# A change to a kernel

A Trainium2 kernel in raw Bass. Each change is traced through the code before it is run; then its result is given, and at the end why.

## The inputs

From the reference program:

~~~python
D_MODEL = 1024
BATCH = 1
SEQ = 512
DEPTH = 2
EPS = 1e-6
RWKV_HEADS = 8
RWKV_HEAD_DIM = 64
RWKV_DIM = RWKV_HEADS * RWKV_HEAD_DIM
DECAY_LORA = 64
AAA_LORA = 64
GATE_LORA = 160
RWKV_IN = 3 * RWKV_DIM + DECAY_LORA + AAA_LORA + GATE_LORA
GN_EPS = 64e-5
MLA_HEADS = 4
MLA_NOPE = 64
MLA_ROPE = 32
MLA_QK = MLA_NOPE + MLA_ROPE
MLA_V = 64
MLA_DIM = MLA_HEADS * MLA_V
Q_LORA = 192
KV_LORA = 128
MLA_IN = Q_LORA + KV_LORA + MLA_ROPE
ROPE_THETA = 10000.0
Q_BLOCK = 128
GMLP_GROUPS = 4
GMLP_GROUP_DIM = 64
GMLP_DIM = GMLP_GROUPS * GMLP_GROUP_DIM
CHUNK = 128
GMLP_IN = 2 * GMLP_DIM
N_IN = RWKV_IN + MLA_IN + GMLP_IN
D_MIX = RWKV_DIM + MLA_DIM + GMLP_DIM
MEM_TOKENS = 256
MEM_HEADS = 4
MEM_HEAD_DIM = 64
MEM_DIM = MEM_HEADS * MEM_HEAD_DIM
N_GROUPS = 4
EXPERTS_PER_GROUP = 8
N_EXPERTS = N_GROUPS * EXPERTS_PER_GROUP
TOP_K = 2
D_EXPERT = 512
MOE_BLOCK = 128
kernel_name = 'hybrid_rwkv7_mla_gmlp_memxattn_hmoe'
~~~

The reference program's inputs, by name, type and shape:

~~~text
x: float32 [1, 512, 1024]
mem: float32 [1, 256, 1024]
positions: int32 [1, 512]
norm_mix_g: float32 [2, 1024]
w_in: float32 [2, 1024, 2688]
shift_mu: float32 [2, 1824]
rwkv_w0: float32 [2, 512]
rwkv_w_up: float32 [2, 64, 512]
rwkv_a0: float32 [2, 512]
rwkv_a_up: float32 [2, 64, 512]
rwkv_g_up: float32 [2, 160, 512]
rwkv_k_k: float32 [2, 512]
rwkv_k_a: float32 [2, 512]
rwkv_r_k: float32 [2, 8, 64]
rwkv_ln_g: float32 [2, 512]
rwkv_ln_b: float32 [2, 512]
mla_q_norm_g: float32 [2, 192]
mla_w_uq: float32 [2, 192, 384]
mla_kv_norm_g: float32 [2, 128]
mla_w_ukv: float32 [2, 128, 512]
mla_q_g: float32 [2, 96]
mla_k_g: float32 [2, 96]
gmlp_v_norm_g: float32 [2, 256]
gmlp_ws: float32 [2, 4, 128, 128]
gmlp_b: float32 [2, 4, 128]
w_out: float32 [2, 1024, 1024]
mem_norm_g: float32 [1024]
mem_w_kv: float32 [1024, 512]
mem_k_g: float32 [64]
norm_mem_g: float32 [2, 1024]
mem_w_q: float32 [2, 1024, 256]
mem_q_g: float32 [2, 64]
mem_w_o: float32 [2, 256, 1024]
norm_ffn_g: float32 [2, 1024]
moe_w_group: float32 [2, 1024, 4]
moe_b_group: float32 [2, 4]
moe_w_expert: float32 [2, 1024, 32]
moe_b_expert: float32 [2, 32]
moe_w1: float32 [2, 32, 1024, 512]
moe_w3: float32 [2, 32, 1024, 512]
moe_w2: float32 [2, 32, 512, 1024]
~~~

## The kernel

This version passes the check below. Parts that the changes do not touch are left out, as marked.

~~~python
import numpy as np
import concourse.bass as bass
from concourse import mybir
from contextlib import ExitStack
F32 = mybir.dt.float32
I32 = mybir.dt.int32
BF16 = mybir.dt.bfloat16
ALU = mybir.AluOpType
ACT = mybir.ActivationFunctionType
AX = mybir.AxisListType.X
P = 128
DEPTH, SEQ, D = 2, 512, 1024
NT = SEQ // P
# ... lines 14 to 19 left out
NG, NE, EPG = 4, 32, 8
DE = 512
HM = DE // P
# ... lines 23 to 53 left out
def build(nc, xT_d, memT_d, pos_d, inv_d, colp_d, memcol_d, w_in_d, lora_d, gup_d, gup2_d, wuq_d, wukv_d, wsT_d,
          gb_d, w_out_d, wkv_d, wm_d, wr_d, br_d, we_d, out_d):
    ctx = ExitStack()
    with ctx:
# ... lines 58 to 62 left out
        def diagonal_blocks(mat):
            step = 32 * P + 32
            return bass.AP(mat.tensor, 0, [[step, P], [P, 32], [1, 32]])
        def diagonal_halves(mat, R, m0, m1):
            return mat[m0:m1, R, R].rearrange("m i j -> i m j")
        def sb(name, shape, dt=F32):
            return ctx.enter_context(nc.sbuf_tensor(name, shape, dt))
# ... lines 70 to 94 left out
        s_yo = [ctx.enter_context(nc.semaphore(f"rows_written{u}")) for u in range(2)]
# ... lines 96 to 99 left out
        B = [ctx.enter_context(nc.psum_tensor(f"bank{i}", [P, 512], F32)) for i in range(8)]
# ... lines 101 to 103 left out
        arena = sb("arena", [P, 10880])
# ... lines 105 to 110 left out
        before = sb("before", [P, P])
# ... lines 112 to 255 left out
        def combine_gather(eng, rows):
            for i in range(NT):
                for k in range(2):
                    eng.indirect_dma_start(out=yg[k][i], out_offset=None, in_=rows,
                                           in_offset=bass.IndirectOffsetOnAxis(ap=slots_i[k][:, i:i + 1],
# ... lines 261 to 507 left out
        for layer in range(DEPTH):
# ... lines 509 to 1297 left out
            b_flip = B[0:4]
# ... lines 1299 to 1337 left out
            with nc.Block() as block:
# ... lines 1339 to 1363 left out
                def _(eng):
# ... lines 1365 to 1406 left out
                    for h in range(HEADS):
# ... lines 1408 to 1411 left out
                        flip_qk(q_sb, h, b_flip[h])
# ... lines 1413 to 1427 left out
                    for h in range(HEADS):
                        eng.wait_ge(s_qc, h + 1)
                        flip_qk(k_sb, h, b_flip[h])
# ... lines 1431 to 1456 left out
                def _(eng):
# ... lines 1458 to 1505 left out
                    for z in range(HEADS):
                        flipped_out(z, b_flip[z])
# ... lines 1508 to 1511 left out
                    for z in range(HEADS, 2 * HEADS):
                        flipped_out(z, b_flip[z - HEADS])
# ... lines 1514 to 1640 left out
            def expert_row(e):
                return bass.ds(e + layer * NE, 1)
# ... lines 1643 to 1755 left out
            sg = [arena[:, 7168 + 256 * u:7424 + 256 * u].rearrange("p (m s) -> p m s", m=HM) for u in range(2)]
            hid = [arena[:, 7680 + 256 * u:7936 + 256 * u].rearrange("p (m s) -> p m s", m=HM) for u in range(2)]
            ysb = [arena[:, 8192 + 512 * u:8704 + 512 * u] for u in range(2)]
# ... lines 1759 to 1765 left out
            rankm = arena[:, 10512:10656].rearrange("p (e i) -> p e i", i=NT)
            rank = arena[:, 10656:10784].rearrange("p (i n) -> p i n", i=NT)
# ... lines 1768 to 1780 left out
            s_rk, s_ct, s_s0 = sem("ranks"), sem("counts"), sem("selection_of_half")
            s_ed, s_ee = sem("expert_difference"), sem("expert_ratio")
            s_sel, s_g, s_ua = sem("selection"), sem("gathered"), sem("up_half_done")
            s_tk, s_mu, s_hr, s_th = sem("tokens_ready"), sem("up_done"), sem("up_copied"), sem("up_flipped")
            s_sg, s_hd, s_dn, s_ys = sem("silu_done"), sem("hidden_ready"), sem("down_done"), sem("rows_ready")
# ... lines 1786 to 1789 left out
            s_h2, s_h3 = sem("token_parts_2"), sem("token_parts_3")
            s_yx = sem("extra_rows_written")
            yo_done = 16 * (NE // 2) * layer
# ... lines 1793 to 1844 left out
            def pe_down(u, bank, slot):
                for m in range(HM):
                    for half in range(2):
                        last = nc.tensor.matmul(bank[CAP * half:CAP * half + CAP, :], hid[u][:, m, :],
                                                down_w(slot, m, half), start=m == 0, stop=m == HM - 1)
                return last
            def up_half(bank, half):
                return bank[:, :].rearrange("p (m a s) -> p m a s", m=HM, a=2)[:, :, half, :]
            ys_halves = ys_d.rearrange("r (a n) -> (r a) n", a=2)
            def store_valid(eng, u, e):
                eng.indirect_dma_start(out=ys_halves[0:2 * NE * CAP, :],
                                       out_offset=bass.IndirectOffsetOnAxis(ap=row_places[:, e:e + 1], axis=0),
                                       in_=ysb[u], in_offset=None, bounds_check=2 * NE * CAP - 1,
                                       oob_is_err=False).then_inc(s_yo[u], 16)
            def store_extra(eng):
                for half in range(2):
                    eng.dma_start(ys_d[NE * CAP:NE * CAP + CAP, 512 * half:512 * half + 512],
                                  ysb[0][CAP * half:CAP * half + CAP, :]).then_inc(s_yx, 16)
            def select(eng, z, ranks, i0=0, i1=NT):
                shape = [P, i1 - i0, GE, CAP]
                return eng.tensor_tensor(selg[z][:, i0:i1, :].rearrange("p i (e s) -> p i e s", e=GE),
                                         slot_iota[:, 0:CAP].unsqueeze(1).unsqueeze(1).to_broadcast(shape),
                                         ranks[:, :, i0:i1].rearrange("p e i -> p i e").unsqueeze(3).to_broadcast(shape),
                                         ALU.is_equal)
            def select_first(eng, i0, i1):
                shape = [P, i1 - i0, 2, CAP]
                return eng.tensor_tensor(sel_first[:, i0:i1, :].rearrange("p i (e s) -> p i e s", e=2),
                                         slot_iota[:, 0:CAP].unsqueeze(1).unsqueeze(1).to_broadcast(shape),
                                         rankm[:, 0:2, i0:i1].rearrange("p e i -> p i e").unsqueeze(3)
                                         .to_broadcast(shape), ALU.is_equal)
            GROUPS = NE // GE
            b_up, b_flip, b_down, b_gather = B[0:2], B[2:4], B[4:6], B[6:8]
            def with_gain(eng, z, k0, n, c0, w, bank):
                gain = colp[:, COLS["g_ffn"] + k0:COLS["g_ffn"] + k0 + n]
                return eng.tensor_tensor(xgg[z][:, k0:k0 + n, c0:c0 + w],
                                         bank[:, 0:n * w].rearrange("p (k s) -> p k s", k=n),
                                         gain.unsqueeze(2).to_broadcast([P, n, w]), ALU.mult)
            def group_width(g):
                return CAP if isinstance(g, int) and g == GROUPS else GS
            with nc.Block() as block:
                @block.sync
                def _(eng):
# ... lines 1887 to 1900 left out
                    eng.wait_ge(s_ht, 2 * NT)
                    eng.wait_ge(s_sq, 2 * KD)
                    eng.dma_start(x_flat, third_up[1]).then_inc(s_x2, 16)
                    def turn(g, u, ups, downs, start=None, last=False, up_e=None, down_e=None):
                        z, x = u % 2, 1 - u % 2
                        up_e = GE * g + (u + 3) if up_e is None else up_e
                        down_e = GE * g + (u + 2) if down_e is None else down_e
                        if ups and start != 1:
                            if start is None or start > 1:
                                eng.wait_ge(s_ua, GE * g + (u + 2))
                                load_unit(eng, x, 0, up_e, s_e[3 * x])
                            eng.wait_ge(s_mu, GE * g + (u + 2))
                            load_unit(eng, x, 1, up_e, s_e[3 * x + 1])
                        if downs:
                            eng.wait_ge(s_dn, GE * g + (u + 1))
                            load_unit(eng, z, 2, down_e, s_e[3 * z + 2])
                        if last and u == GE - 2 and layer < DEPTH - 1:
                            eng.wait_ge(s_ua, NE)
                            load_w_in(eng, slice(layer + 1, layer + 2), (3,))
                    eng.wait_ge(s_ua, 1)
                    load_unit(eng, 0, 0, 4, s_e[0])
                    eng.wait_ge(s_mu, 1)
                    load_unit(eng, 0, 1, 4, s_e[1])
                    eng.wait_ge(s_ua, 2)
                    load_unit(eng, 1, 0, 3, s_e[3])
                    for u in range(GE):
                        turn(0, u, True, True, u)
                    with eng.Fori(1, GROUPS - 1) as g:
                        for u in range(GE):
                            turn(g, u, True, True)
                    if FINAL:
                        turn(GROUPS - 1, 0, True, True)
                        eng.wait_ge(s_ml, 1)
                        e0 = eng.value_load(more_e[:, 0:1], min_val=0, max_val=NE - 1)
                        turn(GROUPS - 1, 1, True, True, up_e=e0)
                        turn(GROUPS - 1, 2, False, True, down_e=e0)
                        eng.wait_ge(s_ys, NE + 3)
                        store_extra(eng)
                        eng.wait_ge(s_yx, 32)
                    else:
                        for u in range(GE):
                            turn(GROUPS - 1, u, u < GE - 3, u < GE - 2, last=True)
                    eng.wait_ge(s_mu, 3)
                    eng.dma_start(x_flat, xs_d).then_inc(s_xb, 16)
                    eng.wait_ge(s_xb, 16)
                    for z in range(2):
                        eng.wait_ge(s_yo[z], 16 * (NE // 2) * (layer + 1))
                @block.gpsimd
                def _(eng):
                    eng.wait_ge(s_wm, 16)
                    eng.tensor_tensor(wmq, wmq, colp[:, COLS["g_mem"]:COLS["g_mem"] + KD].unsqueeze(2)
                                      .to_broadcast([P, KD, 2 * P]), ALU.mult).then_inc(s_wq, 1)
                    eng.tensor_tensor(wr[:, :, :], wr[:, :, :], colp[:, COLS["g_ffn"]:COLS["g_ffn"] + KD].unsqueeze(2)
                                      .to_broadcast([P, KD, NG + NE]), ALU.mult).then_inc(s_wq, 1)
                    def token_rest(z):
                        eng.wait_ge(s_h1, z + 1)
                        if z >= 2:
                            eng.wait_ge(s_h3, z - 1)
# ... lines 1959 to 1964 stand in the diff
                            token_rest(z + 1)
                        cols = slice(512 * (z % 2), 512 * (z % 2) + 512)
                        eng.wait_ge(s_h2, z + 1)
                        eng.wait_ge(s_hx, z + 1)
                        eng.tensor_tensor(parts[2][:, z // 2, cols], rest[z % 2], parts[1][:, z // 2, cols],
                                          ALU.subtract).then_inc(s_h3, 1)
                    eng.wait_ge(s_rp, 1)
                    for e in range(NE):
                        eng.wait_ge(s_ys, e + 3)
                        store_valid(eng, e % 2, e)
                @block.tensor
                def _(eng):
                    for z in range(2):
                        eng.wait_ge(s_wo[z], 16)
                    for c in range(KD):
                        if c >= 4:
                            eng.wait_ge(s_or, c - 3)
                        for k in range(KD):
                            last = nc.tensor.matmul(B[c % 4][:, :], w_out[:, k, c * P:(c + 1) * P], hT[:, k, :],
                                                    start=k == 0, stop=k == KD - 1)
                        last.then_inc(s_o, 1)
                    eng.wait_ge(s_wq, 1)
                    query(eng, 0, 0, KD).then_inc(s_q0, 1)
                    query(eng, 1, 0, 3)
                    query_sums(eng, 0)
                    scores_x(eng, 0)
                    query(eng, 1, 3, KD).then_inc(s_q0, 1)
                    keep_busy(B[6], 3, P)
                    query_sums(eng, 1)
                    flip_x(eng, 0)
                    scores_x(eng, 1)
                    flip_x(eng, 1)
                    keep_busy(B[6], 4, P)
                    pv_x(eng, 0)
                    keep_busy(B[7], 6, P)
                    flip_x(eng, 2)
                    keep_busy(B[7], 4, P)
                    flip_x(eng, 3)
                    keep_busy(B[7], 4, P)
                    pv_x(eng, 1)
                    keep_busy(B[4], 2, P)
                    eng.wait_ge(s_xo, 2)
                    eng.wait_ge(s_wq, 2)
                    for c in range(KD + 2):
                        if c < KD:
                            if c >= 4:
                                eng.wait_ge(s_or, KD + c - 3)
                            for k in range(2):
                                last = nc.tensor.matmul(B[c % 4][:, :], wmo[:, k, c * P:(c + 1) * P], oX[:, k, :],
                                                        start=k == 0, stop=k == 1)
                            last.then_inc(s_o, 1)
                        if c >= 2:
                            eng.wait_ge(s_or, KD + c - 1)
                            last = nc.tensor.matmul(B[6][0:36, :], wr[:, c - 2, :], xT[:, c - 2, :], start=c == 2,
                                                    stop=c == KD + 1)
                    last.then_inc(s_lt, 1)
                    norm_mean(eng, nrm_acc)
# ... lines 2022 to 2039 left out
                    def gather_part(z, part, w):
                        for k in (2 * part, 2 * part + 1):
                            last = pe_gather_k(z, k, w * (k % 2), w, 0, b_gather[part % 2])
                        last.then_inc(s_g, 1)
                    def up(g, z, u, half):
                        w = u % 2
                        third = isinstance(g, int) and g == 0 and u == 2
                        if third:
                            eng.wait_ge((s_x1, s_x2)[half], (48, 16)[half])
                        elif w == 0 and not (isinstance(g, int) and g == 0):
                            eng.wait_ge(s_e[half], 32 * g + 16 * (u // 2))
                        else:
                            eng.wait_ge(s_e[3 * w + half], 32 * g + 16 * (u // 2 + 1))
                        pe_up_half(w, xgg[z][:, :, CAP * u:CAP * u + CAP], half, b_up[w], third).then_inc(
                            (s_ua, s_mu)[half], 1)
                    def flip(g, u):
                        eng.wait_ge(s_hr, GE * g + (u + 1))
                        pe_flip(b_flip[u % 2], hr[u % 2]).then_inc(s_th, 1)
                    def gather(g, z, u):
                        if u == 0:
                            eng.wait_ge(s_sel, g + 3)
                        eng.wait_ge(s_tk, GE * g + (u + 3))
                        gather_part(1 - z, u, group_width(g + 1))
                    def down(g, u):
                        w = u % 2
                        eng.wait_ge(s_e[3 * w + 2], 32 * g + 16 * (u // 2 + 1))
                        eng.wait_ge(s_ys, GE * g + (u + 1))
                        eng.wait_ge(s_hd, GE * g + (u + 1))
                        pe_down(w, b_down[w], w).then_inc(s_dn, 1)
                    def turn(g, z, u, more, ahead):
                        last = u == GE - 1
                        if ahead:
                            if last:
                                eng.wait_ge(s_tk, GE * g + (GE + 2))
                            up(*((g + 1, 1 - z, 0) if last else (g, z, u + 1)), 0)
                        if more and last:
                            gather(g, z, u)
                        flip(g, u)
                        if ahead:
                            if last:
                                eng.wait_ge(s_tk, GE * g + 2 * GE)
                            up(*((g + 1, 1 - z, 0) if last else (g, z, u + 1)), 1)
                        if more and not last:
                            gather(g, z, u)
                        down(g, u)
                    keep_busy(B[7], 1, 4 * P)
                    eng.wait_ge(s_htc, 2 * NT)
                    eng.wait_ge(s_s0, 1)
                    for k in range(4):
                        pe_gather_first(k, b_gather[0], 0, 2)
                        if k == 0:
                            eng.wait_ge(s_sel, 1)
                        last = pe_gather_first(k, b_gather[0], 2, NT)
                    last.then_inc(s_g, 1)
                    for k in range(4, KD):
                        last = pe_gather_first(k, b_gather[1], 0, NT)
                    last.then_inc(s_g, 1)
                    for i in range(NT):
                        last = nc.tensor.matmul(B[2][:, 0:NE], ones[:, :], M[:, i, :], start=i == 0,
                                                stop=i == NT - 1)
                    last.then_inc(s_ct, 1)
                    eng.wait_ge(s_tk, 1)
                    up(0, 0, 0, 0)
# ... lines 2103 to 2111 stand in the diff
                        for k in range(4 * part, 4 * part + 4):
                            last = pe_gather_k(0, k, P * (k % 4), P, P, b_gather[part])
# ... lines 2114 to 2122 stand in the diff
                    down(0, 1)
                    for u in range(2, GE):
                        turn(0, 0, u, True, True)
                    for u in range(GE):
                        turn(1, 1, u, True, True)
                    with eng.Fori(1, GROUPS // 2 - 1) as gg:
                        for z in range(2):
                            for u in range(GE):
                                turn(2 * gg + z, z, u, True, True)
                    for z in range(2):
                        for u in range(GE):
                            turn(GROUPS - 2 + z, z, u, FINAL or z == 0, FINAL or z == 0 or u < GE - 1)
                    if FINAL:
                        turn(GROUPS, 0, 0, False, False)
                @block.scalar
                def _(eng):
                    norm_squares(eng, 1, nrm_sq, 0, None, ACT.Sqrt)
                    eng.wait_ge(s_q0, 1)
                    eng.activation(qx_sq[:, 0, :], B[4][:, :], ACT.Square).then_inc(s_q1, 1)
                    query_root(eng, 0)
                    exp_x(eng, 0, 0, 4)
                    exp_x(eng, 1, 0, 2)
                    eng.wait_ge(s_q0, 2)
                    eng.activation(qx_sq[:, 1, :], B[5][:, :], ACT.Square).then_inc(s_q1, 1)
                    exp_x(eng, 1, 2, 4)
                    query_root(eng, 1)
                    eng.activation(small[:, 628:629], epsc[:, 2:3], ACT.Exp)
                    copy_x(eng, 0)
                    copy_x(eng, 1)
                    exp_x(eng, 2, 0, 4)
                    exp_x(eng, 3, 0, 4)
                    out_x(eng, 0)
                    copy_x(eng, 2)
                    copy_x(eng, 3)
                    out_x(eng, 1)
                    norm_squares(eng, 2, nrm_sq, KD, ACT.Sqrt, None)
                    eng.wait_ge(s_lt, 1)
                    eng.activation(lgT, B[6][0:36, :], ACT.Copy).then_inc(s_ltc, 1)
                    norm_root(eng)
                    eng.wait_ge(s_rr, NT + 1)
                    for z in range(2 * NT):
                        eng.wait_ge(s_ht, z + 1)
                        eng.activation(h_whole[z // 2][:, 512 * (z % 2):512 * (z % 2) + 512], b_turn[z % 4][:, :],
                                       ACT.Copy, scale=rs4[:, z // 2:z // 2 + 1]).then_inc(s_htc, 1)
                    def first_parts(z0, z1):
                        for z in range(z0, z1):
                            cols = slice(512 * (z % 2), 512 * (z % 2) + 512)
                            eng.activation(parts[0][:, z // 2, cols], h_whole[z // 2][:, cols],
                                           ACT.Copy).then_inc(s_h1, 1)
                    eng.wait_ge(s_htc, 2 * NT)
                    first_parts(0, 2)
                    eng.wait_ge(s_gd, 1)
                    eng.activation(eg, eg, ACT.Exp).then_inc(s_ge2, 1)
                    eng.wait_ge(s_ed, 1)
                    eng.activation(ratio, ratio, ACT.Exp).then_inc(s_ee, 1)
                    first_parts(2, 2 * NT)
                    for z in range(2 * NT):
                        eng.wait_ge(s_hx, z + 1)
# ... lines 2181 to 2186 left out
                    def turn(g, u, ahead):
                        w = u % 2
                        eng.wait_ge(s_th, GE * g + (u + 1))
                        eng.activation(sg[w], up_half(b_flip[w], 0), ACT.Silu).then_inc(s_sg, 1)
                        if ahead:
                            up_out(g, u + 1)
                    eng.activation(small[:, 628:629], epsc[:, 2:3], ACT.Silu)
                    up_out(0, 0)
                    with eng.Fori(0, GROUPS - 1) as g:
                        for u in range(GE):
                            turn(g, u, True)
                    for u in range(GE):
                        turn(GROUPS - 1, u, FINAL or u < GE - 1)
                    if FINAL:
                        turn(GROUPS, 0, False)
                @block.vector
                def _(eng):
                    v = vch.on(eng)
                    def add_out(first):
                        for c in range(KD):
                            eng.wait_ge(s_o, first + c + 1)
                            eng.tensor_tensor(xT[:, c, :], xT[:, c, :], B[c % 4][:, :], ALU.add).then_inc(s_or, 1)
                            if c:
                                norm_add(eng, 1 + first // KD, c - 1, nrm_sq, nrm_acc)
                        norm_add(eng, 1 + first // KD, KD - 1, nrm_sq, nrm_acc)
                    add_out(0)
                    query_out(eng, 0)
                    query_factors(eng, 0)
                    max_x(eng, v, 0)
                    max_x(eng, v, 1)
                    norm_x(eng, v, 0)
                    query_out(eng, 1)
                    query_factors(eng, 1)
                    norm_x(eng, v, 1)
                    max_x(eng, v, 2)
                    max_x(eng, v, 3)
                    norm_x(eng, v, 2)
                    norm_x(eng, v, 3)
                    add_out(KD)
                    norm_factors(eng)
                    eng.wait_ge(s_lg, 1)
                    eng.wait_ge(s_rr, NT + 1)
                    v(eng.tensor_tensor(lg, B[7][:, 0:144].rearrange("p (i n) -> p i n", i=NT), bc(rs4, 36), ALU.mult))
                    v(eng.tensor_tensor(lg, lg, row(brb[:, :], 36), ALU.add))
                    def first_max(src, n, best, out, t):
                        v(eng.tensor_reduce(best, src, AX, ALU.max))
                        v(eng.tensor_tensor(out, src, bc(best, n), ALU.is_ge))
                        v(eng.scalar_tensor_tensor(out=t, in0=out, scalar=-1000.0, in1=row(slot_iota[:, 0:n], n),
                                                   op0=ALU.mult, op1=ALU.add))
                        v(eng.tensor_reduce(idx, t, AX, ALU.min))
                        v(eng.tensor_tensor(out, t, bc(idx, n), ALU.is_equal))
                    first_max(lg[:, :, 0:NG], NG, gmax, goh, gt)
                    v(eng.tensor_tensor(eg, lg[:, :, 0:NG], bc(gmax, NG), ALU.subtract))
                    eng.sem_inc(s_gd, 1)
                    v(eng.tensor_scalar(gt, goh, BIG, -BIG, ALU.mult, ALU.add))
                    v(eng.tensor_tensor(em.rearrange("p i (g n) -> p i g n", g=NG),
                                        lg[:, :, NG:NG + NE].rearrange("p i (g n) -> p i g n", g=NG),
                                        gt.unsqueeze(3).to_broadcast([P, NT, NG, EPG]), ALU.add))
                    first_max(em, NE, m1, oh1, tmp)
                    v(eng.scalar_tensor_tensor(out=em, in0=oh1, scalar=-2 * BIG, in1=em, op0=ALU.mult, op1=ALU.add))
                    first_max(em, NE, m2, oh2, tmp)
                    v(eng.tensor_tensor(M, oh1, oh2, ALU.add))
                    eng.sem_inc(s_rt2, 1)
                    v(eng.tensor_tensor(ratio, m2, m1, ALU.subtract))
                    eng.sem_inc(s_ed, 1)
                    v(eng.tensor_scalar(tmp, M, 1e5, -1e5, ALU.mult, ALU.add))
                    eng.wait_ge(s_rk, 1)
                    v(eng.tensor_tensor(rankm[:, 0:NE, :].rearrange("p e i -> p i e"),
# ... lines 2255 to 2260 stand in the diff
                    v(eng.tensor_reduce(gsum, eg, AX, ALU.add))
                    eng.wait_ge(s_ee, 1)
# ... lines 2263 to 2278 stand in the diff
                    place = small[:, 160:192]
                    v(eng.tensor_scalar(place, B[2][:, 0:NE], epsc[:, 6:7], float(-ROW_NONE), ALU.is_gt, ALU.mult))
                    eng.sem_inc(s_ys, 2)
                    v(eng.scalar_tensor_tensor(out=place, in0=slot0[:, :], scalar=2.0, in1=place, op0=ALU.mult,
                                               op1=ALU.add))
                    v(eng.tensor_scalar(place, place, epsc[:, 7:8], None, ALU.add))
                    eng.tensor_copy(row_places[:, :], place).then_inc(s_rp, 1)
                    eng.wait_ge(s_rp, 1)
                    v(eng.tensor_tensor(gates, oh1, bc(gate1, NE), ALU.mult))
                    v(eng.tensor_tensor(tmp, oh2, bc(gate2, NE), ALU.mult))
                    v(eng.tensor_tensor(gates, gates, tmp, ALU.add))
                    v(eng.memset(more_x, 0.0))
                    for b in range(1, SEQ // CAP):
                        v(eng.scalar_tensor_tensor(out=more_x, in0=more_c, scalar=float(b * CAP), in1=more_x,
                                                   op0=ALU.is_gt, op1=ALU.add))
                    v(eng.tensor_tensor_scan(more_cum, scan_keep[0:1, 1:1 + NE], more_x, 0.0, ALU.mult, ALU.add))
                    v(eng.tensor_copy(more_n, more_cum[:, NE - 1:NE]))
                    v(eng.tensor_tensor(more_t, slot_iota[0:1, 0:MORE].unsqueeze(2).to_broadcast([1, MORE, NE]),
                                        more_cum.unsqueeze(1).to_broadcast([1, MORE, NE]), ALU.is_ge))
                    v(eng.tensor_reduce(more_f, more_t, AX, ALU.add))
                    v(eng.tensor_scalar(more_f, more_f, float(NE - 1), None, ALU.min))
                    v(eng.tensor_copy(more_e, more_f))
                    v(eng.tensor_tensor(more_t, more_t, more_x.unsqueeze(1).to_broadcast([1, MORE, NE]), ALU.mult))
                    v(eng.tensor_reduce(more_s, more_t, AX, ALU.add))
                    v(eng.scalar_tensor_tensor(out=more_f, in0=more_s, scalar=-1.0, in1=slot_iota[0:1, 1:1 + MORE],
                                               op0=ALU.mult, op1=ALU.add))
# ... lines 2305 to 2311 stand in the diff
                        b0 = eng.value_load(more_b[:, 0:1], min_val=1, max_val=SEQ // CAP - 1)
                        first = rankm[:, NE, :]
                        v(eng.tensor_scalar(first, rankm[:, bass.ds(e0, 1), :].rearrange("p a i -> p (a i)"),
                                            slot_iota[:, bass.ds(b0 * CAP, 1)], None, ALU.subtract))
                        v(eng.tensor_scalar(inside, first, 0.0, None, ALU.is_ge))
                        v(eng.scalar_tensor_tensor(out=inside, in0=first, scalar=float(CAP), in1=inside,
                                                   op0=ALU.is_lt, op1=ALU.mult))
                        v(eng.tensor_scalar(row33, first, float(NE * CAP), None, ALU.add))
                    for k, (oh, gate) in enumerate(((oh1, gate1), (oh2, gate2))):
                        v(eng.tensor_tensor(tmp, rank, oh, ALU.mult))
                        v(eng.tensor_reduce(slot, tmp, AX, ALU.add))
                        v(eng.tensor_scalar(idx, slot, float(CAP), None, ALU.is_lt))
                        if FINAL:
                            v(eng.tensor_tensor(extra, oh[:, :, bass.ds(e0, 1)].rearrange("p i a -> p (i a)"), inside,
                                                ALU.mult))
                            v(eng.tensor_tensor(idx, idx, extra, ALU.add))
                        v(eng.tensor_tensor(gate, gate, idx, ALU.mult))
                        v(eng.tensor_tensor(tmp, oh, row(slot0[:, :], NE), ALU.mult))
                        v(eng.tensor_reduce(idx, tmp, AX, ALU.add))
                        v(eng.scalar_tensor_tensor(out=slot, in0=slot, scalar=float(CAP - 1), in1=idx,
                                                   op0=ALU.min, op1=ALU.add))
                        if FINAL:
                            v(eng.tensor_tensor(idx, row33, slot, ALU.subtract))
# ... lines 2335 to 2365 stand in the diff
                    with eng.Fori(1, GROUPS // 2 - 1) as gg:
                        for z in range(2):
                            for u in range(GE):
                                turn(2 * gg + z, z, u, True, True)
                    for z in range(2):
                        for u in range(GE):
                            turn(GROUPS - 2 + z, z, u, FINAL or z == 0, FINAL and z == 0)
                    if FINAL:
                        turn(GROUPS, 0, 0, False, False)
            o_sem = {x: sem("more_" + x) for x in ("w", "sel", "g", "xr", "tx", "xg", "up", "hr", "th", "sg", "hid",
                                                   "dn", "ys", "sp", "spt", "spc", "add")}
            n_more = nc.values_load(more_n, min_val=0, max_val=MORE - 1)
            with nc.If(n_more > (1 if FINAL else 0)):
                with nc.Fori(1 if FINAL else 0, n_more) as j:
                    e = nc.values_load(smalli[0:1, bass.ds(16 + j, 1)], min_val=0, max_val=NE - 1)
                    b = nc.values_load(smalli[0:1, bass.ds(32 + j, 1)], min_val=1, max_val=SEQ // CAP - 1)
                    with nc.Block() as block:
                        @block.sync
                        def _(eng):
                            for j in range(3):
                                load_unit(eng, None, j, e, o_sem["w"])
                            eng.wait_ge(o_sem["w"], 48)
                        @block.tensor
                        def _(eng):
                            eng.wait_ge(o_sem["sel"], 1)
                            pe_gather0().then_inc(o_sem["g"], 1)
                            eng.wait_ge(o_sem["xr"], 1)
                            pe_flip(B[2], xr0).then_inc(o_sem["tx"], 1)
                            eng.wait_ge(o_sem["w"], 48)
                            eng.wait_ge(o_sem["xg"], 1)
                            pe_up0().then_inc(o_sem["up"], 1)
                            eng.wait_ge(o_sem["hr"], 1)
                            pe_flip(B[4], hr[0]).then_inc(o_sem["th"], 1)
                            eng.wait_ge(o_sem["hid"], 1)
                            pe_down(0, B[5], None).then_inc(o_sem["dn"], 1)
                            eng.wait_ge(o_sem["sp"], 1)
                            pe_flip(B[1], hr[1]).then_inc(o_sem["spt"], 1)
                            eng.wait_ge(o_sem["spc"], 1)
                            eng.wait_ge(o_sem["ys"], 1)
                            for k in range(KD):
                                rows = slice(CAP * (k // 4), CAP * (k // 4) + CAP)
                                nc.tensor.matmul(B[k][:, :], ysb[0][rows, (k % 4) * P:(k % 4 + 1) * P],
                                                 spread[rows, :], start=True,
                                                 stop=True).then_inc(o_sem["add"], 1)
                        @block.scalar
                        def _(eng):
                            eng.wait_ge(o_sem["g"], 1)
                            eng.activation(xr0, B[0][:, :], ACT.Copy).then_inc(o_sem["xr"], 1)
                            eng.wait_ge(o_sem["up"], 1)
                            eng.activation(hr[0], B[3][:, :], ACT.Copy).then_inc(o_sem["hr"], 1)
                            eng.wait_ge(o_sem["th"], 1)
                            eng.activation(sg[0], up_half(B[4], 0), ACT.Silu).then_inc(o_sem["sg"], 1)
                            eng.wait_ge(o_sem["spt"], 1)
                            eng.activation(spread, B[1][:, :], ACT.Copy).then_inc(o_sem["spc"], 1)
                        @block.vector
                        def _(eng):
                            eng.tensor_tensor(
                                sel0,
                                slot_iota[:, bass.ds(b * CAP, CAP)].unsqueeze(1).to_broadcast([P, NT, CAP]),
                                rankm[:, bass.ds(e, 1), :].rearrange("p a i -> p (a i)").unsqueeze(2)
                                .to_broadcast([P, NT, CAP]), ALU.is_equal).then_inc(o_sem["sel"], 1)
                            eng.wait_ge(o_sem["sel"], 1)
                            for half in range(2):
                                last = eng.tensor_tensor(
                                    hr[1].rearrange("p (i a s) -> p i a s", i=NT, a=2)[:, :, half, :], sel0,
                                    gates[:, :, bass.ds(e, 1)].to_broadcast([P, NT, CAP]), ALU.mult)
# ... lines 2432 to 2438 left out
                            eng.wait_ge(o_sem["sg"], 1)
                            eng.tensor_tensor(hid[0], sg[0], up_half(B[4], 1), ALU.mult).then_inc(o_sem["hid"], 1)
                            eng.wait_ge(o_sem["dn"], 1)
                            eng.tensor_copy(ysb[0], B[5][:, :]).then_inc(o_sem["ys"], 1)
# ... lines 2443 to 2476 left out
def pack(inputs):
    c = np.ascontiguousarray
    L = DEPTH
# ... lines 2480 to 2509 left out
    up = np.stack([rows(i[f"moe_w{j}"].reshape(L * NE, D, DE)).reshape(L * NE, P, 2, 2048) for j in (1, 3)], 3)
    down = rows(i["moe_w2"].reshape(L * NE, DE, D))
    we = np.concatenate([up.reshape(L * NE, P, 2, 4096), down[:, :, None]], 2)
# ... lines 2513 to 2540 left out
~~~

## The check

Each version is built for the chip and then run in the instruction-level simulator with its race detector on. The run must end, and the outputs must be finite and agree with the reference within bounds. A version can fail by a data race, a semaphore race, a deadlock, NaN or inf, wrong values, a read of memory that it has not written, or a refusal by the build. The simulator fills memory that was never written with NaN and refuses most reads of bytes that still belong to an earlier tile.

## Change 1, to the kernel above

~~~diff
--- before.py
+++ after.py
@@ -1959,6 +1959,7 @@
                         eng.tensor_tensor(rest[z % 2], h_whole[z // 2][:, 512 * (z % 2):512 * (z % 2) + 512],
                                           parts[0][:, z // 2, 512 * (z % 2):512 * (z % 2) + 512],
                                           ALU.subtract).then_inc(s_hx, 1)
+                    eng.wait_ge(s_sel, 1)
                     token_rest(0)
                     for z in range(2 * NT):
                         if z < 2 * NT - 1:
@@ -2103,9 +2104,11 @@
                     eng.wait_ge(s_tk, 2)
                     up(0, 0, 0, 1)
                     up(0, 0, 1, 0)
-                    up(0, 0, 1, 1)
                     eng.wait_ge(s_ys, 2)
                     flip(0, 0)
+                    up(0, 0, 1, 1)
+                    down(0, 0)
+                    flip(0, 1)
                     eng.wait_ge(s_h3, 2 * NT)
                     eng.wait_ge(s_sel, 2)
                     for part in range(2):
@@ -2114,9 +2117,7 @@
                         last.then_inc(s_g, 1)
                     eng.wait_ge(s_tk, 3)
                     up(0, 0, 2, 0)
-                    down(0, 0)
                     gather(0, 0, 0)
-                    flip(0, 1)
                     eng.wait_ge(s_tk, 4)
                     up(0, 0, 2, 1)
                     gather(0, 0, 1)
@@ -2255,6 +2256,15 @@
                                         B[1][:, 0:128].rearrange("p (i n) -> p i n", i=NT), tmp, ALU.add))
                     select_first(eng, 0, 2).then_inc(s_s0, 1)
                     select_first(eng, 2, NT).then_inc(s_sel, 1)
+                    def gather_out(n, z, part, w):
+                        eng.wait_ge(s_g, n)
+                        with_gain(eng, z, 2 * part, 2, 0, w, b_gather[part % 2]).then_inc(s_tk, 1)
+                    def gather_first(pair):
+                        for part in range(2):
+                            eng.wait_ge(s_g, 2 * pair + part + 1)
+                            with_gain(eng, 0, 4 * part, 4, P * pair, P, b_gather[part]).then_inc(s_tk, 1)
+                    v(eng.tensor_copy(rank, B[1][:, 0:128].rearrange("p (i n) -> p i n", i=NT)))
+                    gather_first(0)
                     select(eng, 0, rankm[:, 0:GE, :]).then_inc(s_sel, 1)
                     select(eng, 1, rankm[:, GE:2 * GE, :]).then_inc(s_sel, 1)
                     eng.wait_ge(s_ge2, 1)
@@ -2263,16 +2273,7 @@
                     v(eng.scalar_tensor_tensor(out=gate1, in0=ratio, scalar=1.0, in1=gsum, op0=ALU.add, op1=ALU.mult))
                     v(eng.reciprocal(gate1, gate1))
                     v(eng.tensor_tensor(gate2, gate1, ratio, ALU.mult))
-                    v(eng.tensor_copy(rank, B[1][:, 0:128].rearrange("p (i n) -> p i n", i=NT)))
                     v(eng.memset(rankm[:, NE:NE + GE, :], -1e5))
-                    def gather_out(n, z, part, w):
-                        eng.wait_ge(s_g, n)
-                        with_gain(eng, z, 2 * part, 2, 0, w, b_gather[part % 2]).then_inc(s_tk, 1)
-                    def gather_first(pair):
-                        for part in range(2):
-                            eng.wait_ge(s_g, 2 * pair + part + 1)
-                            with_gain(eng, 0, 4 * part, 4, P * pair, P, b_gather[part]).then_inc(s_tk, 1)
-                    gather_first(0)
                     v = vch.on(eng)
                     eng.wait_ge(s_ct, 1)
                     v(eng.tensor_copy(more_c, B[2][0:1, 0:NE]))
@@ -2305,7 +2306,33 @@
                     v(eng.tensor_scalar(more_f, more_f, float(SEQ // CAP - 1), None, ALU.min))
                     v(eng.tensor_copy(more_b, more_f))
                     eng.sem_inc(s_ml, 1)
+                    def rows_out(g, u):
+                        w = u % 2
+                        eng.wait_ge(s_dn, GE * g + (u + 1))
+                        if not (isinstance(g, int) and g == 0 and u < 2):
+                            eng.wait_ge(s_yo[w], 32 * g + 16 * (u // 2) + yo_done)
+                        eng.tensor_copy(ysb[w], b_down[w][:, :]).then_inc(s_ys, 1)
+                    def gate_out(g, u):
+                        w = u % 2
+                        eng.wait_ge(s_sg, GE * g + (u + 1))
+                        eng.tensor_tensor(hid[w], sg[w], up_half(b_flip[w], 1), ALU.mult).then_inc(s_hd, 1)
+                    def tokens(g, z, u, ranks):
+                        gather_out(GE * g + (GE + u + 1), 1 - z, u, group_width(g + 1))
+                        if u == 0 and ranks:
+                            select(eng, z, rankm[:, bass.ds(GE * (g + 2), GE), :]).then_inc(s_sel, 1)
+                    def turn(g, z, u, more, ranks):
+                        if more and u == GE - 1:
+                            tokens(g, z, u, ranks)
+                        gate_out(g, u)
+                        if more and u < GE - 1:
+                            tokens(g, z, u, ranks)
+                        rows_out(g, u)
+                    gate_out(0, 0)
+                    eng.wait_ge(s_h3, 2 * NT)
+                    rows_out(0, 0)
                     gather_first(1)
+                    gate_out(0, 1)
+                    tokens(0, 0, 0, True)
                     if FINAL:
                         eng.wait_ge(s_ml, 1)
                         e0 = eng.value_load(more_e[:, 0:1], min_val=0, max_val=NE - 1)
@@ -2335,31 +2362,9 @@
                             v(eng.tensor_tensor(idx, idx, extra, ALU.mult))
                             v(eng.tensor_tensor(slot, slot, idx, ALU.add))
                         v(eng.tensor_copy(slots_i[k], slot))
-                    def rows_out(g, u):
-                        w = u % 2
-                        eng.wait_ge(s_dn, GE * g + (u + 1))
-                        if not (isinstance(g, int) and g == 0 and u < 2):
-                            eng.wait_ge(s_yo[w], 32 * g + 16 * (u // 2) + yo_done)
-                        eng.tensor_copy(ysb[w], b_down[w][:, :]).then_inc(s_ys, 1)
-                    def gate_out(g, u):
-                        w = u % 2
-                        eng.wait_ge(s_sg, GE * g + (u + 1))
-                        eng.tensor_tensor(hid[w], sg[w], up_half(b_flip[w], 1), ALU.mult).then_inc(s_hd, 1)
-                    def tokens(g, z, u, ranks):
-                        gather_out(GE * g + (GE + u + 1), 1 - z, u, group_width(g + 1))
-                        if u == 0 and ranks:
-                            select(eng, z, rankm[:, bass.ds(GE * (g + 2), GE), :]).then_inc(s_sel, 1)
-                    def turn(g, z, u, more, ranks):
-                        if more and u == GE - 1:
-                            tokens(g, z, u, ranks)
-                        gate_out(g, u)
-                        if more and u < GE - 1:
-                            tokens(g, z, u, ranks)
-                        rows_out(g, u)
-                    gate_out(0, 0)
-                    rows_out(0, 0)
-                    tokens(0, 0, 0, True)
-                    for u in range(1, GE):
+                    tokens(0, 0, 1, True)
+                    rows_out(0, 1)
+                    for u in range(2, GE):
                         turn(0, 0, u, True, True)
                     for u in range(GE):
                         turn(1, 1, u, True, True)
~~~

### Trace

1. Hunks in order.
 - gpsimd waits `s_sel` 1 before `token_rest(0)`.
 - The PE opening becomes up(1,0), `s_ys` 2, flip 0, up(1,1), down 0, flip 1. It touches B[1], B[2], B[4], B[3].
 - Later `down(0, 0)` and `flip(0, 1)` leave the PE queue.
 - On vector, the `rank` copy from B[1] and `gather_first(0)` (B[6], B[7], xgg[0]) move ahead of the two selects and the gate arithmetic.
 - Their old places are emptied; `v = vch.on(eng)` stays.
 - The helpers are defined earlier. Vector now runs gate_out 0, wait `s_h3` 8, rows_out 0, gather_first(1), gate_out 1, tokens 0, all before the slot arithmetic.
 - After the slots come tokens 1, rows_out 1, then turns 2 and 3.

2. Can the gpsimd wait close a cycle? `s_sel` reaches 1 at `select_first(eng, 2, NT)`, behind `s_rk` 1. Scalar supplies `s_h1` and receives `s_gd` and `s_ed` from vector before that select. The printed PE code needs `s_htc` and `s_s0`, not `s_h3`, until after flip 1. The `s_rk` producer is left out; nothing printed links it to gpsimd's parts.

3. B[1] is read by the `rank` copy and written by `up(0, 0, 1, 0)`. PE reaches that after `eng.wait_ge(s_tk, 2)`, and both tk increments follow the copy on vector. `v(...)` serves elsewhere as completion before a bare `sem_inc`, so its chaining also covers the copy. B[1] is safe.

4. Do the moved gathers need the later selects? `pe_gather_first` waits `s_s0` and `s_sel` 1, both issued before them. Its s_g values 1 and 2 feed `gather_first(0)`. The selects then raise `s_sel` to 2 and 3, which pair 1 and `gather(0,0,0)` wait for. gsum still waits `s_ge2`, and gate1 still waits `s_ee`.

5. PE opening, with GE = 4. `flip(0,0)` writes B[2], where counts live. Vector reads B[2] for more_c and place before `eng.sem_inc(s_ys, 2)`, and PE waits 2. Flip also needs s_hr 1, from the scalar copy after up 0. Flip gives s_th 1, scalar Silu gives s_sg 1, and vector's gate_out 0 gives s_hd 1. `up(0,0,1,1)` gives s_mu 2, scalar copies hr[1], and flip 1 finds s_hr 2. down 0 needs s_ys 1 (already 2), s_hd 1 and s_e[2] 16. That first weight load is in left-out lines.

6. Does vector's new `s_h3` wait deadlock against PE? PE waits h3 8 itself, after down 0. gpsimd raises it from s_h1, s_h2, s_hx alone, and its row stores come after the loop. Vector then finds s_dn 1 and raises s_ys to 3. PE gathers pair 1 to s_g 3 and 4; gather_first(1) raises s_tk to 3 and 4.

7. PE then runs up(2,0), gather 0 (tk 3, s_g 5), tk 4, up(2,1), gather 1 (s_g 6), and down 1, which waits s_hd 2. Vector's gate_out 1 needs s_sg 2, produced after flip 1. tokens 0 takes s_g 5 and raises tk to 5; tokens 1 takes s_g 6 and raises it to 6; rows_out 1 takes s_dn 2. The chain progresses.

8. Reuse in the later turns. Up 2 overwrites B[0] after flip 0 saw s_hr 1. Up 3 overwrites B[1] after s_hr 2. Flip 2 overwrites B[2] after down 0 saw s_hd 1. Flip 3 needs s_hd 2, seen by down 1. gate_out 2 reuses hid[0] after rows_out 0 saw s_dn 1. rows_out 2 waits s_yo[0] 16 beyond the base; gpsimd stores row 0 on s_ys 3 and s_rp. In turn 2, gather waits tk 5 and down waits s_ys 3. The middle loops and the last pair keep their text and counts: turn(1,1,0) waits s_g 9, after group 0's 8.

9. Is selg[0] overwritten too soon by tokens 0? It waits s_g 5, and matmuls complete in order, so pair 1's reads at s_g 3 and 4 are over. The select reads rankm columns 8 to 11; the FINAL block writes row NE only.

10. Could early hid[0] or ysb[0] writes hit live bytes? hid[0] is arena 7680:7936, ysb[0] is 8192:8704. rank and rankm start at 10512, clear of both. ysb follows `eng.wait_ge(s_h3, 2 * NT)`, so gpsimd's rest reads are over. hid[0] precedes that wait; the placement of `rest`, oh1, gates and xgg is left out, so no overlap can be shown. sg[0] was already written without an h3 wait.

11. Two VectorE writes to `hid` and `ysb` read PSUM through one tensor input at most; dtypes and shapes are unchanged.

12. No fault follows from the printed lines. The riskiest access is the early write of ysb[0], closed by vector's `s_h3` wait; hid[0] before it is the residual risk, as a race. The counts balance, so a pass is forecast.

Verdict before the run: it passes the check (chance of passing: 80 in 100).

### Result

The version passed the check. It also gave the right result on a Trainium2 chip.

## Why change 1 passed

A near version failed with a data race:

~~~text
RaceCondition: Single-core race (core 0)
WRITE(arena) without proper synchronization with prior op READ(arena) which is Pool instruction #96, but this WRITE is only synchronized with Pool instructions through #95.
Prior Instruction I-3112 :  PL TensorTensor wait:S[token_rests]>=7 out=[dt.bfloat16@arena_set+11264:[[21760, 128], [1, 512]]] in=[dt.float32@arena_set+8192:[[10880, 128], [1, 512]], dt.bfloat16@arena_set+7168:[[21760, 128], [1, 512]]] op=AluOpType.subtract  update:S[token_parts_3]++1
Current Instruction I-5556 : DVE TensorCopy wait:S[down_done]>=1 out=[dt.float32@arena_set+8192:[[10880, 128], [1, 512]]] in=[dt.float32@bank4_set:[[512, 128], [1, 512]]]  update:S[rows_ready]++1
~~~

From that version to this one:

~~~diff
--- before.py
+++ after.py
@@ -1960,5 +1960,5 @@
                                           parts[0][:, z // 2, 512 * (z % 2):512 * (z % 2) + 512],
                                           ALU.subtract).then_inc(s_hx, 1)
-                    eng.wait_ge(s_tk, 2)
+                    eng.wait_ge(s_sel, 1)
                     token_rest(0)
                     for z in range(2 * NT):
@@ -2329,4 +2329,5 @@
                         rows_out(g, u)
                     gate_out(0, 0)
+                    eng.wait_ge(s_h3, 2 * NT)
                     rows_out(0, 0)
                     gather_first(1)
~~~

The easiest break is `rows_out(0, 0)`, which writes `ysb[0]` at arena 8192:8704. The near version's message shows Pool reading that same float32 range, as `rest[0]` in the `z == 6` subtraction. This is its last reader: it waits `token_rests` 7 and raises `token_parts_3`.

Before the change, vector reached `rows_out(0, 0)` only after `gather_first(1)`. That waited for `s_g` 3 and 4, which the PE raised after its own `eng.wait_ge(s_h3, 2 * NT)`. The change moves `down(0, 0)` ahead of that PE wait and `rows_out(0, 0)` ahead of `gather_first(1)`. `s_dn` 1 then says nothing about the subtraction. Likely it covers Pool only through `token_rest(7)`, because scalar waits `s_hx` 8 before its first `up_out`. That fits the message's "#95".

Vector's new `eng.wait_ge(s_h3, 2 * NT)` requires all eight subtractions to complete, including #96, and restores the order. It cannot close a cycle: gpsimd's eight subtractions need `s_sel` 1, which vector raised earlier, plus `s_h1`, `s_h2`, `s_hx` and gpsimd's own earlier `s_h3` counts. The other differing line, `s_sel` 1 for `s_tk` 2, only lets Pool start earlier and orders none of these reads before the write. The rule, that a write needs proper synchronization with every earlier reader of its bytes on another engine, is the one that the message applies to this pair. A build with only one of the two edits is not shown.

The trace in hindsight. The forecast was right. Step 10 decided it, with step 6 for the cycle: the early `ysb[0]` write is safe only through vector's `s_h3` wait. Step 6 is false in "gpsimd raises it from s_h1, s_h2, s_hx alone": the new `eng.wait_ge(s_sel, 1)` stands before the whole loop, and `token_rest` waits `s_h3` itself for z of 2 or more. Step 2's check of `s_sel` keeps the conclusion.

Step 3 rested on the left-out chaining of `v`, step 5 on left-out first weight loads, and step 10 on the left-out placement of `rest`; the message supplies that of `rest[0]`. The pass settles the doubt about `hid[0]` before the wait for this checker: no race was reported. The correct chip run found no wrong result, but does not prove that order.

To carry over. When a consumer is moved ahead of a step whose semaphore carried another engine's wait, list the last readers of the bytes it overwrites and wait for a count that covers the last one on each engine. A count from an earlier instruction on a reader's engine can fall one instruction short.
